# A change to a kernel

A Trainium2 kernel in raw Bass. Each change is traced through the code before it is run; then its result is given, and at the end why.

## The inputs

From the reference program:

~~~python
D_MODEL = 2048
BATCH = 1
SEQ = 512
DEPTH = 2
DEC_BATCH = 8
DEC_SEQ = 4
PAST_LEN = 2048
PAGE_SIZE = 128
N_A_LAYERS = DEPTH // 2
N_B_LAYERS = DEPTH - N_A_LAYERS
CONV_WIDTH = 3
CONV_DIM = D_MODEL
N_HEADS = 8
HEAD_DIM = D_MODEL // (2 * N_HEADS)
V_DIM = 2 * HEAD_DIM
QK_DIM = N_HEADS * 2 * HEAD_DIM
ATTN_DIM = N_HEADS * V_DIM
ROT_DIM = HEAD_DIM // 4
ROPE_THETA = 500000.0
Q_BLOCK = 128
EPS = 1e-6
LAMBDA_INITS = tuple(0.8 - 0.6 * math.exp(-0.3 * (N_A_LAYERS + j)) for j in range(N_B_LAYERS))
kernel_name = 'yoco_shortconv_diffattn_step'
_drawn_inputs = setup_inputs
def setup_inputs(seed: int = 0) -> dict:
    key = jax.random.key(seed)
    ks = jax.random.split(key, 20)
    f32 = jnp.float32
    n_pages = PAST_LEN // PAGE_SIZE
    n_used = DEC_BATCH * n_pages
    n_phys = n_used + max(1, n_used // 4)
    def nrm(k, shape, scale):
        return jax.random.normal(k, shape, f32) * scale
    def gain(k, shape):
        return 1.0 + 0.02 * jax.random.normal(k, shape, f32)
    page_table = jax.random.permutation(ks[0], n_phys)[:n_used].reshape(DEC_BATCH, n_pages).astype(jnp.int32)
    return {
        'x_prompt': nrm(ks[1], (BATCH, SEQ, D_MODEL), 1.0),
        'x_sample': nrm(ks[2], (DEC_BATCH, DEC_SEQ, D_MODEL), 1.0),
        'state_conv': nrm(ks[3], (N_A_LAYERS, DEC_BATCH, CONV_WIDTH - 1, CONV_DIM), 1.0),
        'cache_k': nrm(ks[4], (n_phys, PAGE_SIZE, N_HEADS, 2, HEAD_DIM), 1.0),
        'cache_v': nrm(ks[5], (n_phys, PAGE_SIZE, N_HEADS, V_DIM), 1.0),
        'page_table': page_table,
        'norm_a': gain(ks[6], (N_A_LAYERS, D_MODEL)),
        'w_in_a': nrm(ks[7], (N_A_LAYERS, D_MODEL, 4 * CONV_DIM), D_MODEL ** -0.5),
        'conv_w': nrm(ks[8], (N_A_LAYERS, CONV_WIDTH, CONV_DIM), CONV_WIDTH ** -0.5),
        'w_out_a': nrm(ks[9], (N_A_LAYERS, CONV_DIM, D_MODEL), CONV_DIM ** -0.5),
        'norm_kv': gain(ks[10], (D_MODEL,)),
        'w_kv': nrm(ks[11], (D_MODEL, QK_DIM + ATTN_DIM), D_MODEL ** -0.5),
        'k_norm': gain(ks[12], (HEAD_DIM,)),
        'norm_b': gain(ks[13], (N_B_LAYERS, D_MODEL)),
        'w_in_b': nrm(ks[14], (N_B_LAYERS, D_MODEL, QK_DIM + ATTN_DIM), D_MODEL ** -0.5),
        'q_norm': gain(ks[15], (N_B_LAYERS, HEAD_DIM)),
        'lam': nrm(ks[16], (N_B_LAYERS, 4, HEAD_DIM), 0.1),
        'subln_w': gain(ks[17], (N_B_LAYERS, V_DIM)),
        'w_out_b': nrm(ks[18], (N_B_LAYERS, ATTN_DIM, D_MODEL), ATTN_DIM ** -0.5),
    }
def setup_inputs(seed=0):
    import zlib
    import numpy as np
    out = dict(_drawn_inputs(seed))
    spreads = {}
    factors = {'norm_kv': 2.833, 'k_norm': 3.044, 'norm_b': 5.992, 'q_norm': 8.0, 'subln_w': 8.0}
    for name, (base, spread) in spreads.items():
        noise = np.random.default_rng([zlib.crc32(name.encode()), seed]).standard_normal(out[name].shape)
        drawn = base * np.exp(spread * noise) if base else spread * noise
        out[name] = __import__('jax').numpy.asarray(drawn.astype(out[name].dtype))
    for name, factor in factors.items():
        out[name] = (out[name] * factor).astype(out[name].dtype)
    return out
~~~

## The kernel

This version passes the check below. Parts that the changes do not touch are left out, as marked.

~~~python
import math
from contextlib import ExitStack
import concourse.bass as bass
from concourse import mybir
F32 = mybir.dt.float32
F32R = mybir.dt.float32r
I32 = mybir.dt.int32
ALU = mybir.AluOpType
ACT = mybir.ActivationFunctionType
AX = mybir.AxisListType
ds = bass.ds
P = 128
D = 2048
KT = D // P
SEQ = 512
NSEQ, NEW = 8, 4
CONV = 3
H = 8
# ... lines 19 to 24 left out
G = 2
GP = SEQ // G
GS = NSEQ * NEW // G
GT = GP + GS
T = G * GT
TT = SEQ // P
# ... lines 31 to 36 left out
GA, GKV, GB, CW, KN_, QN_, SUB, LAM = 0, 16, 32, 48, 96, 97, 98, 100
# ... lines 38 to 42 left out
    def __init__(self, eng, sem, base=0):
        self.eng, self.sem, self.base, self.n = eng, sem, base, 0
# ... lines 45 to 48 left out
def after(eng, sem, n):
    if n > 0:
        eng.wait_ge(sem, n)
# ... lines 52 to 74 left out
def rsqrt(act, step, at, total, n, m, out, out_squared=None):
    act.activation(out, total, ACT.Ln, bias=m.EPSC[0:total.shape[0], 0:1], scale=1.0 / n).then_inc(step, 1)
    act.wait_ge(step, at + 1)
# ... lines 78 to 101 left out
    m.RS = sb("rs", [P, T])
# ... lines 103 to 106 left out
    m.PS = ctx.enter_context(nc.psum_tensor("psum", [P, 8, 512], F32))
    return m
def read_inputs(nc, m, d, st, following):
    with ExitStack() as ctx:
        def sb(name, shape, dt=F32):
            return ctx.enter_context(nc.sbuf_tensor(name, shape, dt))
        def sem(name):
            return new_sem(nc, m, name)
# ... lines 115 to 132 left out
        def _(sp):
            rows = [(GA, d["norm_a"].rearrange("l (k p) -> (l k) p", p=P), 16),
# ... lines 135 to 141 left out
            sp.dma_start(xs[:, :, :], d["x_sample"].rearrange("(g b) t c -> (b t) g c", g=G)).then_inc(small_in, 16)
# ... lines 143 to 146 left out
            for at, src, n in rows:
                sp.dma_start(prow[at:at + n, :], src).then_inc(par_in, 16)
# ... lines 149 to 169 left out
        def _(act):
            for k in range(KT):
# ... lines 172 to 174 left out
                act.activation(grouped(m.XH[:, k * T:(k + 1) * T]), xt, ACT.Copy).then_inc(xh_ready, 1)
# ... lines 176 to 183 left out
            act.activation(m.WH[0][:, :], m.RAW[0][:, :], ACT.Copy).then_inc(hi_ready, 1)
        @block.vector
        def _(dve):
# ... lines 187 to 199 left out
            dve.tensor_copy(st.STATE[:, :], m.PS[:, 5, 0:KT * GS]).then_inc(dve_step, 1)
# ... lines 201 to 232 left out
def conv_in(nc, m, d, st, following):
    cols = CONV_IN_COLS
    NB = 4 * KT
    with ExitStack() as ctx:
        def sb(name, shape, dt=F32):
            return ctx.enter_context(nc.sbuf_tensor(name, shape, dt))
        def sem(name):
            return new_sem(nc, m, name)
        raw = m.RAW
        at = T + KT * GS
# ... lines 243 to 289 left out
        def _(act):
            def split_hi(j, p):
                if isinstance(j, int) and j * 4 + p == NB:
                    act.wait_ge(raw_in[0], 16 * (NB // 2 + 1))
                else:
                    act.wait_ge(scaled, j * 4 + (p + 1))
                act.wait_ge(block_done, j * 4 + (p + 1))
                act.activation(m.WH[p % 2][:, :], raw[p % 2][:, :], ACT.Copy).then_inc(hi_ready, 1)
            def body(j):
# ... lines 299 to 304 left out
                act.activation(lastr[:, :], m.PS[0:18, 6, 0:P], ACT.Copy).then_inc(lr_ready, 1)
# ... lines 306 to 312 left out
                act.activation(st.YH[:, ds(j * T, T)], zs[:, :], ACT.Copy).then_inc(yh_ready, 1)
# ... lines 314 to 320 left out
        def _(dve):
# ... lines 322 to 327 left out
            def split_lo(j, p):
                dve.wait_ge(hi_ready, j * 4 + (p + 1))
                dve.wait_ge(block_done, j * 4 + (p + 1))
                dve.tensor_tensor(m.WL[p % 2][:, :], raw[p % 2][:, :], m.WH[p % 2][:, :].bitcast(F32),
                                  ALU.subtract).then_inc(lo_ready, 1)
# ... lines 333 to 403 left out
def conv_out(nc, m, d, st, following):
    with ExitStack() as ctx:
        def sb(name, shape, dt=F32):
            return ctx.enter_context(nc.sbuf_tensor(name, shape, dt))
        def sem(name):
            return new_sem(nc, m, name)
# ... lines 410 to 450 left out
        def _(act):
            def split_hi(j, s):
                if isinstance(j, int) and j + s == KT:
                    act.wait_ge(scaled, 1)
                else:
                    act.wait_ge(raw_in[s % 2], j * 8 + 16 * (s // 2 + 1))
                act.wait_ge(block_done, j + (s + 1))
                act.activation(m.WH[s % 2][:, :], raw[s % 2][:, :], ACT.Copy).then_inc(hi_ready, 1)
            def body(j):
                for s in range(2):
                    split_hi(j, s + 1)
                    act.wait_ge(x1_ready, j + (s + 1))
                    act.activation(m.XH[:, ds((j + s) * T, T)], x1[s][:, :], ACT.Copy).then_inc(xh_ready, 1)
# ... lines 464 to 479 left out
        def _(dve):
            dve.sem_inc(lo_ready, SLOTS + 1)
            dve.sem_inc(x1_split, 1)
            def split_lo(j, s):
                dve.wait_ge(hi_ready, j + (s + 1))
                dve.wait_ge(block_done, j + (s + 1))
                dve.tensor_tensor(m.WL[s % 2][:, :], raw[s % 2][:, :], m.WH[s % 2][:, :].bitcast(F32),
                                  ALU.subtract).then_inc(lo_ready, 1)
# ... lines 488 to 525 left out
NT = G * GS
SMALL = 5
KINDS = "qzkv"
# ... lines 529 to 531 left out
GRP = 4
NG = NPG // GRP
TURN = 32
HALF = D // 2
QUAD = HALF // 2
UNITS = NSEQ * 2 * NG * 2
FIRST_UNIT_STEP = KT + 2
# ... lines 539 to 544 left out
def units_of(n):
    at = n - FIRST_UNIT_STEP
    if not 0 <= at < len(UNITS_IN_STEP):
        return {}
    first, many = sum(UNITS_IN_STEP[:at]), UNITS_IN_STEP[at]
# ... lines 550 to 552 left out
def moves_in(half):
    unit = 8 * half + 9
    if unit >= UNITS:
# ... lines 556 to 558 left out
class Softmax:
    def __init__(self, nc, m, d, st):
        def sem(name):
            return new_sem(nc, m, name)
        def work(n, rows=P):
            self.at += n
            return m.WORK[0:rows, self.at - n:self.at]
        self.m, self.d, self.st, self.at = m, d, st, 0
# ... lines 567 to 573 left out
        assert self.at <= 6 * T
# ... lines 575 to 603 left out
    def load(self, act, i, half_out):
        if i < NSEQ:
            after(act, self.wt_ready, i)
            act.wait_ge(half_out, 32 * (i + 1))
# ... lines 608 to 612 left out
    def group_new(self, act, i):
# ... lines 614 to 617 left out
        for c in range(4):
            at = slice(c * 2 * NEW, (c + 1) * 2 * NEW)
            ins = act.activation(self.wtn4[i % 2][c * 32:(c + 1) * 32, at], self.wtn[:, at], ACT.Copy)
# ... lines 621 to 650 left out
    def weights(self, dve, i):
# ... lines 652 to 656 left out
        inv4 = inv.rearrange("p (h c q) -> p h c q", h=H, c=2)
# ... lines 658 to 662 left out
        new4 = self.new_of(i).rearrange("p (h c q) -> p h c q", h=H, c=2)
        dve.tensor_tensor(self.wtn.rearrange("p (h q) -> p h q", h=H), new4[:, :, 0, :], new4[:, :, 1, :], ALU.add)
# ... lines 665 to 688 left out
def project_and_score(nc, m, d, st, soft, block):
    N = len(KINDS) * KT
    two = Bag()
    with ExitStack() as ctx:
        def sb(name, shape, dt=F32):
            return ctx.enter_context(nc.sbuf_tensor(f"h_{name}", shape, dt))
        def sem(name):
            return new_sem(nc, m, f"h_{name}")
# ... lines 697 to 700 left out
        kth = [sb(f"keys_turned{f}", [P, GRP * QUAD]) for f in range(2)]
# ... lines 702 to 705 left out
        rows = sb("rows", [P, TT * P])
        srows = sb("srows", [GS, G * P])
        pair_in = [sem(f"pair_in{s}") for s in range(2)]
        tables_in, ids_in = sem("tables_in"), sem("ids_in")
        scaled, hi_ready, lo_ready = sem("scaled"), sem("hi_ready"), sem("lo_ready")
        block_done, evacuated = sem("block_done"), sem("evacuated")
# ... lines 712 to 718 stand in the diff
        blank, qblk_ready, kt_ready, unit_scored = sem("blank"), sem("qblk_ready"), sem("kt_ready"), sem("unit_scored")
        sct_ready, moved, half_out = sem("sct_ready"), sem("moved"), sem("half_out")
        psum = [m.PS[:, 2 * s:2 * s + 2, :] for s in range(2)]
        ROWS, SROWS, KEYS = 4, 5, [6, 7]
# ... lines 723 to 727 left out
        def turns(n):
# ... lines 729 to 731 left out
        def turns_before(n):
            return sum(turns(x) for x in range(n))
        def kept_before(n):
            return sum(kind_of(x) != "v" for x in range(n))
# ... lines 736 to 742 stand in the diff
        def columns(bufs, n):
            if n < 2:
                return tiles(bufs[0][:, n * D:(n + 1) * D])
# ... lines 746 to 749 left out
        def _(sp):
# ... lines 751 to 778 left out
            for n in range(N):
                if n % 2 == 0 and n and n + 2 < N:
# ... lines 781 to 785 left out
                for unit in units_of(n).values():
                    if unit % 2:
                        for _ in range(GRP):
                            if loaded < UNITS // 2 * GRP:
                                load_keys(loaded)
                                loaded += 1
            assert loaded == UNITS // 2 * GRP
# ... lines 793 to 799 left out
        def _(act):
# ... lines 801 to 803 left out
            out_s = {"k": d["new_k_sample"].rearrange("(g b) t h c d -> (b t) g (h c d)", g=G),
                     "v": d["new_v_sample"].rearrange("(g b) t h e -> (b t) g (h e)", g=G)}
            scratch = {"q": d["q_scratch"], "k": d["k_scratch"], "z": d["z_scratch"]}
            def scale_pair(p):
# ... lines 808 to 810 left out
                for k in range(KT):
                    wk = w[:, k * 2 * P:(k + 1) * 2 * P]
                    ins = act.activation(wk, wk, ACT.Copy, scale=m.PAR[:, gain + k:gain + k + 1])
                ins.then_inc(scaled, 1)
            def scale_second():
                for k in range(KT):
                    wk = m.RAW[1][:, k * P:(k + 1) * P]
                    ins = act.activation(wk, wk, ACT.Copy, scale=m.PAR[:, GB + k:GB + k + 1])
                ins.then_inc(scaled, 1)
            def split_hi(n):
                after(act, block_done, n - 1)
                act.wait_ge(scaled, n // 2 + 1)
                src = tiles(m.RAW[1]) if n == 1 else columns(m.PAIR_RAW, n)
                act.activation(tiles(m.WH[n % 2][:, :]), src, ACT.Copy).then_inc(hi_ready, 1)
            def store(n):
                s, kind, local = n % 2, kind_of(n), n % KT
                if kind != "v":
                    act.wait_ge(tile_ready, kept_before(n) + 1)
                    act.dma_start(scratch[kind][local].rearrange("p (g t) -> p g t", g=G),
# ... lines 830 to 843 stand in the diff
                s = n % 2
                act.wait_ge(evacuated, n + 1)
# ... lines 846 to 854 left out
            def lay_queries(half):
                i, hh = half // 2, half % 2
                after(act, unit_scored, (half - 1) * 2 * NG)
                act.wait_ge(tile_ready, KT)
                for b in range(P // TURN):
                    for c in range(4):
                        ins = act.activation(
# ... lines 862 to 864 left out
                            [:, hh * PART:(hh + 1) * PART, i * NEW:(i + 1) * NEW], ACT.Copy)
                ins.then_inc(qblk_ready, 1)
            def move_scores(half):
                act.wait_ge(sct_ready, 2 * (half + 1))
                after(act, half_out, 16 * half)
                for b in range(P // TURN):
                    for a in range(4):
                        ins = act.activation(
                            prh[b * TURN:(b + 1) * TURN, :].rearrange("p (x a q) -> p x a q", a=4, q=NEW)[:, :, a, :],
                            sct[a * TURN:(a + 1) * TURN, :].rearrange("p (x m) -> p x m", m=TURN)[:, :, b * NEW:(b + 1) * NEW],
                            ACT.Copy)
                ins.then_inc(moved, 1)
                act.wait_ge(moved, half + 1)
                act.dma_start(st.SCORES[half // 2][:, half % 2 * 512:(half % 2 + 1) * 512], prh[:, :]).then_inc(half_out, 16)
# ... lines 879 to 882 left out
            for n in range(N):
                if n >= 1:
                    square(n - 1)
                if n + 1 < N:
                    split_hi(n + 1)
                if n >= 3:
                    store(n - 3)
# ... lines 890 to 895 left out
                if n == SOFT_STEP:
                    act.wait_ge(tile_ready, 3 * KT)
                    soft.load(act, 0, half_out)
                if n == SOFT_STEP + 7:
                    soft.exp(act, 0)
                if n % 2 == 0 and n + 2 < N:
                    scale_pair(n // 2 + 1)
            soft.group_new(act, 0)
            soft.load(act, 1, half_out)
            two.store, two.move_scores = store, move_scores
        @block.vector
        def _(dve):
            chain = Chain(dve, dve_step)
            soft.chain = Chain(dve, soft.dve_soft)
            def split_lo(n):
                dve.wait_ge(hi_ready, n)
                src = tiles(m.RAW[1]) if n == 1 else columns(m.PAIR_RAW, n)
                dve.tensor_tensor(columns(m.PAIR_LO, n), src, tiles(m.WH[n % 2][:, :].bitcast(F32)), ALU.subtract).then_inc(lo_ready, 1)
            def evacuate(n):
                s = n % 2
                dve.wait_ge(block_done, n + 1)
                if kind_of(n) == "v":
                    after(dve, turned, turns_before(n - 1))
                    after(dve, scratch_out[s], 16 * kept_in_slot(n))
# ... lines 920 to 922 left out
            def finish(n):
# ... lines 924 to 929 left out
                after(dve, scratch_out[s], 16 * kept_in_slot(n))
                after(dve, turned, turns_before(n - 1))
# ... lines 932 to 946 left out
                dve.tensor_copy(keep[:, local * G * GS:(local + 1) * G * GS].rearrange("p (g t) -> p g t", g=G),
                                grouped(t[:, :])[:, :, GP:GT]).then_inc(tile_ready, 1)
            def turn_unit(u):
                after(dve, unit_scored, u - 1)
                for pair in range(GRP // 2):
# ... lines 952 to 955 left out
                    dve.transpose(kth[u % 2][:, pair * 2 * QUAD:(pair + 1) * 2 * QUAD].rearrange("p (s x) -> p s x", s=2),
# ... lines 957 to 960 left out
            def turn_scores(b):
                dve.wait_ge(unit_scored, 4 * b + 4)
# ... lines 963 to 967 left out
            split_lo(1)
            for n in range(N):
# ... lines 970 to 976 left out
                if n >= 1 and n + 1 < N:
                    split_lo(n + 1)
# ... lines 979 to 990 left out
                for at in "BCD":
                    if at in units:
                        turn_unit(units[at])
            turn_scores(UNITS // 4 - 1)
            dve.memset(m.PS[:, OUT, :], 0.0).then_inc(out_blank, 1)
            evacuate(N - 1)
        @block.tensor
        def _(pe):
            def hi_part(n, ks):
                for k in ks:
                    for x in (m.XH, m.XL):
                        for g in range(G):
# ... lines 1003 to 1019 left out
            def turn_tile(pe, n):
                if not turns(n):
# ... lines 1022 to 1027 left out
                after(pe, rows_ready, turns_before(n) * 2)
                for x in range(TT):
                    pe.transpose(m.PS[:, ROWS, x * P:(x + 1) * P],
                                 t[:, (x // 2) * GT + (x % 2) * P:(x // 2) * GT + (x % 2 + 1) * P], m.IDENT[:, :])
                for g in range(G):
                    last = pe.transpose(m.PS[0:GS, SROWS, g * P:(g + 1) * P], t[:, g * GT + GP:(g + 1) * GT], m.IDENT[:, :])
                last.then_inc(turned, 1)
            def score(u):
# ... lines 1036 to 1044 left out
                keys = kth[u % 2][:, :].rearrange("p (s x j) -> p s x j", s=GRP, j=TURN)
# ... lines 1046 to 1051 left out
                last.then_inc(unit_scored, 1)
            first, second = range(KT // 2), range(KT // 2, KT)
            for n in range(N):
# ... lines 1055 to 1065 left out
                if n >= SOFT_STEP:
                    pe.wait_ge(rows_ready, turns_before(n - 2) * 2)
# ... lines 1068 to 1094 left out
            two.turn_tile = turn_tile
    return two
def attend_and_project(nc, m, d, st, soft, two, block):
# ... lines 1098 to 1103 left out
    FIRST = H * HP
# ... lines 1105 to 1108 left out
    with ExitStack() as ctx:
        def sb(name, shape, dt=F32):
            return ctx.enter_context(nc.sbuf_tensor(name, shape, dt))
        def sem(name):
            return new_sem(nc, m, name)
# ... lines 1114 to 1131 left out
        pwt = sb("prompt_weights", [P, 2048])[:, :]
        ro = [early[:, 1024:1536]] * (H - 1) + [pwt[:, 1536:2048]]
        osq = [early[:, 0:1024]] * (H - 1) + [pwt[:, 0:1024]]
# ... lines 1135 to 1138 left out
        rows = after_heads[:, 2048:2048 + SEQ]
# ... lines 1140 to 1143 left out
        rlast, xs1, srows = wt[0][:, 0:H * NT], wt[1], pr[:, 512:1024]
# ... lines 1145 to 1147 left out
        turned, rows_ready, rows_out = sem("x2_turned"), sem("x2_rows_ready"), sem("x2_rows_out")
# ... lines 1149 to 1152 left out
        prompt_scored, prompt_maxed, prompt_exp, prompt_w = (sem("prompt_scored"), sem("prompt_maxed"), sem("prompt_exp"),
# ... lines 1154 to 1163 left out
        def rows_of(x):
            return TT - 1 - x
# ... lines 1166 to 1177 left out
        def _(sp):
            n_phys = d["cache_v"].shape[0]
            cache_v = d["cache_v"].rearrange("n p h e -> n p (h e)")
            wout = d["w_out_b"][0]
            def load_pair(p):
# ... lines 1183 to 1188 stand in the diff
                else:
                    after(sp, block_done, 2 * p - 2)
                sp.sem_inc(granted, 1)
                sp.dma_start(tiles(raw[p % 2]), wout.rearrange("(k p) n -> p k n", p=P)
                             [:, :, 2 * p * P:2 * (p + 1) * P]).then_inc(pair_in[p % 2], 16)
            def load_x(n):
                if n < 2:
                    sp.wait_ge(prompt_scored, H * TT)
                after(sp, x2_ready, n - 1)
                sp.sem_inc(granted, 1)
                sp.dma_start(xr[n % 2].rearrange("p (g t) -> p g t", g=G), grouped(d["x_scratch"][n])[:, :, 0:GP]).then_inc(x_in[n % 2], 16)
            def load_page(n):
# ... lines 1201 to 1205 left out
                if n < 4:
                    sp.wait_ge(two.kt_ready, 2 * UNITS - 5 + n // 2 * 4 + n % 2)
                elif n < NR:
                    sp.wait_ge(two.unit_scored, UNITS - 1)
# ... lines 1210 to 1227 left out
        def _(pool):
            def gate(r):
# ... lines 1230 to 1233 left out
                pool.wait_ge(normed, r + 1)
                pool.tensor_tensor(o, o, zh, ALU.mult).then_inc(y_ready, 1)
                pool.wait_ge(yh_ready, r + 1)
# ... lines 1237 to 1243 stand in the diff
            for r in range(H):
                gate(r)
            pool.wait_ge(vnew_in, 64)
        @block.scalar
        def _(act):
            out_p = d["y_prompt"].rearrange("o (t p) c -> p (o t) c", p=P)
            out_s = d["y_sample"].rearrange("b t c -> (b t) c")
            def take_rows(i):
                act.wait_ge(out_done, i + 1)
                after(act, o_turned, i)
                act.activation(osb[:, :], m.PS[:, OUT, :], ACT.Copy).then_inc(osb_ready, 1)
            def load_inner(r):
                if r >= H:
                    return
                after(act, o_done, r - 1)
                if r == 0:
# ... lines 1260 to 1266 stand in the diff
                    act.dma_start(dst[r % 2].rearrange("p (c t) -> p c t", c=2),
                                  src.rearrange("m p t -> p m t")[:, 2 * r:2 * r + 2, :]).then_inc(inner_in[r % 2], 16)
                act.dma_start(vh[r % 2].rearrange("p (t e) -> p t e", t=TT),
# ... lines 1270 to 1274 left out
            def prompt_exps(r, x):
                qb = rows_of(x)
                n = (qb + 1) * P
                act.wait_ge(prompt_maxed, r * TT + x + 1)
                for c in range(2):
                    act.activation(pp[x % 2][:, c * SEQ:c * SEQ + n], m.PS[:, score_bank(x) + c, 0:n], ACT.Exp, scale=SCALE,
                                   bias=pmx[:, c:c + 1], accum_out=pden[:, c:c + 1]).then_inc(prompt_exp, 1)
            def prompt_weights(r, x):
                qb = rows_of(x)
                act.wait_ge(prompt_turned, r * TT + x + 1)
                act.activation(pwt.rearrange("p (b t) -> p b t", b=TT)[:, 0:qb + 1, qb * P:(qb + 1) * P],
                               m.PS[:, PWT, 0:(qb + 1) * P].rearrange("p (b t) -> p b t", t=P), ACT.Copy).then_inc(prompt_wt, 1)
# ... lines 1287 to 1289 left out
            def norm_o(r):
                act.wait_ge(osq_sum, r + 1)
                after(act, y_ready, r)
                rsqrt(act, o_ln, r * 2, m.PS[:, TRN, :], VD, m, ro[r])
            def split_y(r):
                act.wait_ge(y_ready, r + 1)
                act.activation(yh[:, r * 2 * SEQ:(r + 1) * 2 * SEQ], o, ACT.Copy).then_inc(yh_ready, 1)
                if r + 1 < H:
                    load_gate(r + 1)
            def split_hi(n):
                if n < NP:
                    act.wait_ge(pair_in[n // 2 % 2], 16 * (n // 4 + 1))
                    after(act, block_done, n - 1)
                    act.activation(tiles(wh[n % 2][:, :]), columns(raw, n), ACT.Copy).then_inc(hi_ready, 1)
            def store(n):
                if n >= 0:
                    act.wait_ge(turned, n + 1)
                    after(act, rows_out, n * 16)
                    act.activation(rows, m.PS[:, BB + n % 2, :], ACT.Copy).then_inc(rows_ready, 1)
                    act.wait_ge(rows_ready, n + 1)
                    act.dma_start(out_p[:, :, n * P:(n + 1) * P], rows.rearrange("p (t c) -> p t c", t=TT)).then_inc(rows_out, 16)
            def head_step(r, j):
# ... lines 1312 to 1327 stand in the diff
                        square_o(H - 1)
                        norm_o(H - 1)
                    split_hi(n + 1)
                if j == 1 and n == 0:
                    split_y(H - 1)
                if j == 2:
                    store(n - 1)
            def seq_step(i, p):
# ... lines 1336 to 1338 left out
                    soft.exp(act, i + 1)
                if p == 13 and i + 1 < NSEQ:
# ... lines 1341 to 1361 stand in the diff
            take_rows(NSEQ - 1)
            act.wait_ge(v_used, NV)
            for g in range(G):
                act.dma_start(xs1.rearrange("p (m g t) -> p m g t", m=KT, g=G)[:, :, g, :],
                              d["x_scratch"].rearrange("m p (g t) -> p m g t", g=G)[:, :, g, GP:GT]).then_inc(xs1_in, 16)
# ... lines 1367 to 1371 left out
            rsqrt(act, fin_r, 0, m.PS[:, OUT, 0:H * NT], VD, m, rlast)
# ... lines 1373 to 1375 left out
            store(NP - 1)
            act.wait_ge(s_copied, 1)
            for c in range(4):
                act.dma_start(out_s[:, c * 512:(c + 1) * 512], srows[c * B:(c + 1) * B, :]).then_inc(s_out, 16)
            act.wait_ge(rows_out, 16 * NP)
            act.wait_ge(s_out, 64)
        @block.vector
        def _(dve):
# ... lines 1384 to 1391 left out
            def prompt_max(r, x):
                qb = rows_of(x)
                n, s = (qb + 1) * P, score_bank(x)
                dve.wait_ge(prompt_scored, r * TT + x + 1)
                for c in range(2):
                    dg = m.PS[:, s + c, qb * P:n]
                    ins = dve.tensor_tensor(dg, dg, mask_diag, ALU.add)
                prompt.link(ins)
                prompt.link(dve.tensor_reduce(pmx, m.PS[:, s:s + 2, 0:n], AX.X, ALU.max))
                dve.tensor_scalar(pmx, pmx, -SCALE, None, ALU.mult).then_inc(prompt_maxed, 1)
            def prompt_mix(r, x):
                n, w = (rows_of(x) + 1) * P, pp[x % 2]
                dve.wait_ge(prompt_exp, r * (2 * TT) + (2 * x + 2))
                prompt.link(dve.reciprocal(pinv, pden))
                prompt.link(dve.tensor_scalar(w[:, SEQ:SEQ + n], w[:, SEQ:SEQ + n], pinv[:, 1:2], m.NLAM[:, 0:1],
                                              ALU.mult, ALU.mult))
                dve.scalar_tensor_tensor(out=w[:, 0:n], in0=w[:, 0:n], scalar=pinv[:, 0:1], in1=w[:, SEQ:SEQ + n],
                                         op0=ALU.mult, op1=ALU.add).then_inc(prompt_w, 1)
# ... lines 1410 to 1413 left out
            def split_lo(n):
                if n < NP:
                    dve.wait_ge(hi_ready, n + 1)
                    dve.tensor_tensor(columns(lo, n), columns(raw, n), tiles(wh[n % 2][:, :].bitcast(F32)), ALU.subtract).then_inc(lo_ready, 1)
            def add_x(n):
                if n >= 0:
                    dve.wait_ge(block_done, n + 1)
                    dve.wait_ge(x_in[n % 2], 16 * (n // 2 + 1))
                    after(dve, turned, n - 1)
# ... lines 1423 to 1437 stand in the diff
                        take_o(H - 1)
                    add_x(n - 1)
                if j == 1:
                    split_lo(n + 1)
            def seq_step(i, p):
                if p == 2 and i:
                    take_out(i - 1)
                if i + 1 < NSEQ:
# ... lines 1446 to 1450 left out
                        soft.shift(dve, i + 1)
                    if p == 9:
# ... lines 1453 to 1464 stand in the diff
            block_step(DONE, 0)
            take_out(NSEQ - 1)
# ... lines 1467 to 1469 left out
            o4 = ost[:, :].rearrange("p (h e t) -> p h e t", h=H, e=2)
            z4 = st.ZS[:, :].rearrange("p (h e t) -> p h e t", h=H, e=2)
            r3 = rlast.rearrange("p (h t) -> p h t", h=H)
# ... lines 1473 to 1480 left out
            dve.tensor_copy(srows, m.PS[:, SOUT, :]).then_inc(s_copied, 1)
        @block.tensor
        def _(pe):
# ... lines 1484 to 1487 left out
            def project(n, part, parts):
                for at in range(part * NM // parts, (part + 1) * NM // parts):
                    low, k, x = ORDER[at]
                    if at == 0:
                        pe.wait_ge(hi_ready, n + 1)
                        if n < 2:
                            pe.wait_ge(o_taken, H)
                            pe.wait_ge(yl_ready, H - 1)
                        else:
                            pe.wait_ge(x2_ready, n - 1)
                    if at == 2 * early:
                        pe.wait_ge(lo_ready, n + 1)
                    if at == 3 * early and n == 0:
                        pe.wait_ge(yl_ready, H)
                    w = columns(lo, n)[:, k, :] if low else wh[n % 2][:, k * P:(k + 1) * P]
                    last = pe.matmul(m.PS[:, A + n % 2, :], w, (yh, yl)[x][:, k * SEQ:(k + 1) * SEQ], start=(at == 0),
                                     stop=(at == NM - 1), skip_group_check=True)
                if part == parts - 1:
                    last.then_inc(block_done, 1)
            def turn_x2(n):
                if n >= 0:
                    pe.wait_ge(x2_ready, n + 1)
                    after(pe, rows_ready, n - 1)
                    for t in range(TT):
                        last = pe.transpose(m.PS[:, BB + n % 2, t * P:(t + 1) * P], x2[n % 2][:, t * P:(t + 1) * P], m.IDENT[:, :])
                    last.then_inc(turned, 1)
            def turn_rows(i):
                pe.wait_ge(osb_ready, i + 1)
                after(pe, out_taken, i)
                after(pe, o_ln, 2 * min((i + 1) * NPG // HP, H) - 1)
                for t in range(4):
                    last = pe.transpose(m.PS[:, TRN, t * P:(t + 1) * P], osb[:, t * P:(t + 1) * P], m.IDENT[:, :])
                last.then_inc(o_turned, 1)
            def prompt_scores(r, x):
# ... lines 1522 to 1528 stand in the diff
                    after(pe, o_taken, r)
                else:
                    pe.wait_ge(prompt_exp, r * (2 * TT) + 2 * (x - 1))
                for c in range(2):
                    last = pe.matmul(m.PS[:, score_bank(x) + c, 0:(qb + 1) * P], qh[r % 2][:, c * SEQ + qb * P:c * SEQ + (qb + 1) * P],
                                     kh[r % 2][:, c * SEQ:c * SEQ + (qb + 1) * P], start=True, stop=True)
                last.then_inc(prompt_scored, 1)
            def prompt_turn(r, x):
                qb = rows_of(x)
                pe.wait_ge(prompt_w, r * TT + x + 1)
                after(pe, prompt_wt, r * TT + x)
                if r == 0 and x == 0:
                    pe.wait_ge(two.rows_ready, 2 * two.turns)
                for kb in range(qb + 1):
                    last = pe.transpose(m.PS[:, PWT, kb * P:(kb + 1) * P], pp[x % 2][:, kb * P:(kb + 1) * P], m.IDENT[:, :])
                last.then_inc(prompt_turned, 1)
            def prompt_out(r):
                pe.wait_ge(prompt_wt, r * TT + TT)
                for e in range(2):
                    for kb in range(TT):
                        last = pe.matmul(m.PS[:, A + e, kb * P:SEQ], vh[r % 2][:, kb * VD + e * P:kb * VD + (e + 1) * P],
                                         pwt[:, kb * SEQ + kb * P:(kb + 1) * SEQ], start=(kb == 0), stop=(kb == TT - 1),
# ... lines 1551 to 1577 left out
            def use_tile(k):
                page_landed(pe, NV + k)
                for c in range(4):
                    last = pe.matmul(m.PS[c * B:(c + 1) * B, SOUT, :], st.ZS[:, k * NT:(k + 1) * NT],
                                     ring[(NV + k) % NR][:, c * 512:(c + 1) * 512], start=(k == 0), stop=False, skip_group_check=True)
# ... lines 1583 to 1592 stand in the diff
                if j in (4, 6):
# ... lines 1594 to 1599 stand in the diff
                if p == 1 and i:
                    turn_rows(i - 1)
                if i + 1 < NSEQ:
# ... lines 1603 to 1609 left out
                    use_new(i)
            pe.wait_ge(two.out_blank, 1)
            two.turn_tile(pe, two.N - 2)
# ... lines 1613 to 1624 stand in the diff
                        prompt_squares(H - 1)
                    project(n, q, BPS[n])
                    if q == 1:
# ... lines 1628 to 1635 left out
            for e in range(2):
                last = pe.matmul(m.PS[:, OUT, 0:H * NT], m.ONES[:, :],
                                 pr[:, 0:HC * NT].rearrange("p (h e t) -> p h e t", h=H, e=2)[:, :, e, :],
# ... lines 1639 to 1643 left out
            for n in range(DONE + 1, NP):
                for q in range(4):
# ... lines 1646 to 1648 left out
                    if used == 0:
                        pe.wait_ge(ys_ready, 2)
                        pe.wait_ge(prompt_wt, H * TT)
# ... lines 1652 to 1661 left out
def build(nc, d):
    with ExitStack() as ctx:
# ... lines 1664 to 1667 left out
        st.SCORES = nc.dram_tensor("score_scratch", (NSEQ, P, NPG * HC * NEW), F32, kind="Internal").ap()
        st.QS, st.KS, st.ZS = (ctx.enter_context(nc.sbuf_tensor(f"{name}_sample", [P, HC * G * GS], F32)) for name in "qkz")
        with ExitStack() as x:
# ... lines 1671 to 1673 left out
            with ExitStack() as a:
                st.RS2, st.STATE = m.WORK[:, 0:T], m.WORK[:, T:T + KT * GS]
                read_inputs(nc, m, d, st, (d["w_in_a"][0], CONV_IN_COLS[0:2]))
                st.YH = a.enter_context(nc.sbuf_tensor("y_hi", [P, KT * T], F32R))
                st.YL = a.enter_context(nc.sbuf_tensor("y_lo", [P, KT * T], F32R))
# ... lines 1679 to 1686 left out
            two = project_and_score(nc, m, d, st, soft, block)
        attend_and_project(nc, m, d, st, soft, two, block)
_INS = ['x_prompt', 'x_sample', 'state_conv', 'cache_k', 'cache_v', 'page_table', 'norm_a', 'w_in_a', 'conv_w',
        'w_out_a', 'norm_kv', 'w_kv', 'k_norm', 'norm_b', 'w_in_b', 'q_norm', 'lam', 'subln_w', 'w_out_b']
_OUTS = [('y_prompt', (1, SEQ, D)), ('y_sample', (NSEQ, NEW, D)), ('new_k_prompt', (1, SEQ, H, 2, HD)),
         ('new_v_prompt', (1, SEQ, H, VD)), ('new_conv_prompt', (1, 1, CONV - 1, D)),
         ('new_k_sample', (NSEQ, NEW, H, 2, HD)), ('new_v_sample', (NSEQ, NEW, H, VD)),
         ('new_conv_sample', (1, NSEQ, CONV - 1, D))]
def _rope_tables():
    import numpy as np
    inv = np.float32(THETA) ** (-np.arange(0, ROT, 2, dtype=np.float32) / np.float32(ROT))
    sample = PAST + np.tile(np.arange(NEW), NSEQ // G)
    pos = np.concatenate([np.concatenate([np.arange(g * GP, (g + 1) * GP), sample]) for g in range(G)])
# ... lines 1700 to 1725 left out
~~~

## The check

Each version is built for the chip and then run in the instruction-level simulator with its race detector on. The run must end, and the outputs must be finite and agree with the reference within bounds. A version can fail by a data race, a semaphore race, a deadlock, NaN or inf, wrong values, a read of memory that it has not written, or a refusal by the build. The simulator fills memory that was never written with NaN and refuses most reads of bytes that still belong to an earlier tile.

## Change 1, to the kernel above

~~~diff
--- before.py
+++ after.py
@@ -712,7 +712,7 @@
         sq_ready, summed, r_step, tile_ready = sem("sq_ready"), sem("summed"), sem("r_step"), sem("tile_ready")
         turned, rows_ready, granted, dve_step = sem("turned"), sem("rows_ready"), sem("granted"), sem("dve_step")
         scratch_out = [sem(f"scratch_out{s}") for s in range(2)]
-        rows_out = sem("rows_out")
+        rows_out, last_out = sem("rows_out"), sem("last_out")
         page_in = [sem(f"page_in{s}") for s in range(NRING)]
         blank_banks = sem("blank_banks")
         two.out_blank = out_blank = sem("out_blank")
@@ -736,7 +736,7 @@
         def kept_in_slot(n):
             return sum(kind_of(x) != "v" for x in range(n % 2, n, 2))
         two.N, two.kt_ready, two.unit_scored, two.block_done, two.evacuated = N, kt_ready, unit_scored, block_done, evacuated
-        two.half_out, two.rows_out, two.rows_ready, two.scratch_out = half_out, rows_out, rows_ready, scratch_out
+        two.half_out, two.rows_out, two.rows_ready, two.scratch_out, two.last_out = half_out, rows_out, rows_ready, scratch_out, last_out
         two.tile_ready = tile_ready
         two.kept = [kept_in_slot(N + s) for s in range(2)]
         two.turns = turns_before(N)
@@ -830,14 +830,20 @@
                                   grouped(tile[s][:, :])[:, :, 0:GP]).then_inc(scratch_out[s], 16)
                 if turns(n):
                     act.wait_ge(turned, turns_before(n) + 1)
-                    after(act, rows_out, turns_before(n) * 32)
-                    act.activation(rows[:, :], m.PS[:, ROWS, :], ACT.Copy).then_inc(rows_ready, 1)
-                    act.activation(srows[:, :], m.PS[0:GS, SROWS, 0:G * P], ACT.Copy).then_inc(rows_ready, 1)
+                    if n < N - 2:
+                        rp, rs, out = rows[:, :], srows[:, :], rows_out
+                        after(act, rows_out, turns_before(n) * 32)
+                    else:
+                        rp, rs = (kth[1][0:k, (n + 2 - N) * 768 + at:(n + 2 - N) * 768 + to] for k, at, to in ((P, 0, 512), (GS, 512, 768)))
+                        out = last_out
+                        act.wait_ge(unit_scored, UNITS)
+                    act.activation(rp, m.PS[:, ROWS, :], ACT.Copy).then_inc(rows_ready, 1)
+                    act.activation(rs, m.PS[0:GS, SROWS, 0:G * P], ACT.Copy).then_inc(rows_ready, 1)
                     act.wait_ge(rows_ready, turns_before(n) * 2 + 2)
                     act.dma_start(out_p[kind][:, :, local * P:(local + 1) * P],
-                                  rows[:, :].rearrange("p (t c) -> p t c", t=TT)).then_inc(rows_out, 16)
+                                  rp.rearrange("p (t c) -> p t c", t=TT)).then_inc(out, 16)
                     act.dma_start(out_s[kind][:, :, local * P:(local + 1) * P],
-                                  srows[:, :].rearrange("p (g c) -> p g c", g=G)).then_inc(rows_out, 16)
+                                  rs.rearrange("p (g c) -> p g c", g=G)).then_inc(out, 16)
             def square(n):
                 if kind_of(n) == "v":
                     return
@@ -1183,6 +1189,7 @@
                 if p == 0:
                     sp.wait_ge(two.unit_scored, UNITS)
                     sp.wait_ge(two.half_out, 32 * NSEQ)
+                    sp.wait_ge(two.last_out, 64)
                 elif p == 1:
                     sp.wait_ge(prompt_scored, H * TT)
                     sp.wait_ge(o_done, H - 1)
@@ -1237,7 +1244,8 @@
                 at = slice(r * 2 * SEQ, (r + 1) * 2 * SEQ)
                 pool.tensor_tensor(yl[:, at], o, yh[:, at].bitcast(F32), ALU.subtract).then_inc(yl_ready, 1)
             pool.wait_ge(two.evacuated, two.N)
-            pool.wait_ge(two.rows_out, 32 * two.turns)
+            pool.wait_ge(two.rows_out, 32 * (two.turns - 2))
+            pool.wait_ge(two.last_out, 64)
             for c in range(4):
                 pool.dma_start(vnew[c * B:(c + 1) * B, :],
                                d["new_v_sample"].rearrange("b t h e -> (b t) (h e)")[:, c * 512:(c + 1) * 512]).then_inc(vnew_in, 16)
@@ -1260,7 +1268,9 @@
                     act.wait_ge(two.block_done, two.N - 2)
                     for f in range(2):
                         act.wait_ge(two.scratch_out[f], 16 * two.kept[f])
-                    act.wait_ge(two.rows_out, 32 * (two.turns - KT + 2))
+                act.wait_ge(two.rows_out, 32 * (two.turns - KT + min(2 * r + 2, KT - 2)))
+                if r == H - 1:
+                    act.wait_ge(two.last_out, 64)
                 if r == 1:
                     act.wait_ge(two.block_done, two.N)
                 for dst, src in ((qh, d["q_scratch"]), (kh, d["k_scratch"])):
@@ -1312,16 +1322,23 @@
                 if j == 0 and r:
                     load_inner(r + 1)
                     square_o(r - 1)
-                    prompt_exps(r, 0)
-                if j == 1 and r:
-                    norm_o(r - 1)
-                if j in (2, 4, 6):
+                if j == 0 and r == H - 1:
+                    split_hi(0)
+                if j == 1:
+                    prompt_weights(r, 0)
+                    if r:
+                        norm_o(r - 1)
+                if j == 2:
+                    prompt_exps(r, 1)
+                if j in (4, 6):
                     prompt_weights(r, j // 2 - 1)
                     prompt_exps(r, j // 2)
                 if j == 5 and r:
                     split_y(r - 1)
                 if j == 7:
                     prompt_weights(r, 3)
+                if j == 8 and r + 1 < H:
+                    prompt_exps(r + 1, 0)
             def block_step(n, j):
                 if j == 0:
                     if n == 0:
@@ -1341,21 +1358,20 @@
                     soft.group_new(act, i + 1)
                     soft.load(act, i + 2, two.half_out)
             load_inner(0)
-            for b in range(two.N - 3, two.N):
-                two.store(b)
             two.move_scores(2 * NSEQ - 1)
+            two.store(two.N - 3)
+            two.store(two.N - 2)
             act.wait_ge(two.block_done, two.N)
             load_gate(0)
             prompt_exps(0, 0)
-            act.wait_ge(two.rows_out, 32 * two.turns)
+            two.store(two.N - 1)
             act.wait_ge(two.half_out, 32 * NSEQ)
+            act.wait_ge(two.rows_out, 32 * (two.turns - 2))
             load_inner(1)
             for v in range(NV):
                 r, j, n, q = place(v)
                 seq_step(v // NPG, v % NPG)
                 if r is not None:
-                    if r == H - 1 and j == 5:
-                        split_hi(0)
                     head_step(r, j)
                 else:
                     block_step(n, q)
@@ -1423,15 +1439,17 @@
                     dve.tensor_tensor(x2[n % 2], m.PS[:, A + n % 2, :], xr[n % 2], ALU.add).then_inc(x2_ready, 1)
             def head_step(r, j):
                 if j == 0:
+                    prompt_mix(r, 0)
                     if r:
                         take_o(r - 1)
-                    prompt_max(r, 0)
-                if j == 1:
-                    prompt_mix(r, 0)
+                if j == 1 and r == H - 1:
+                    split_lo(0)
                 if j in (2, 4, 6):
                     prompt_max(r, j // 2)
                 if j in (3, 5, 7):
                     prompt_mix(r, j // 2)
+                if j == 8 and r + 1 < H:
+                    prompt_max(r + 1, 0)
             def block_step(n, j):
                 if j == 0:
                     if n == 0:
@@ -1453,12 +1471,11 @@
                         soft.sum(dve, i + 1)
                     if p == 12:
                         soft.weights(dve, i + 1)
+            prompt_max(0, 0)
             for v in range(NV):
                 r, j, n, q = place(v)
                 if r is not None:
                     head_step(r, j)
-                    if r == H - 1 and j == 6:
-                        split_lo(0)
                 else:
                     block_step(n, q)
                 seq_step(v // NPG, v % NPG)
@@ -1522,7 +1539,7 @@
                 qb = rows_of(x)
                 if x == 0:
                     pe.wait_ge(inner_in[r % 2], 48 * (r // 2 + 1))
-                    after(pe, prompt_exp, r * (2 * TT))
+                    after(pe, prompt_exp, r * (2 * TT) - 2)
                     if r == 0:
                         pe.wait_ge(two.evacuated, two.N)
                 elif x == 1:
@@ -1583,10 +1600,12 @@
                 last.then_inc(v_used, 1)
             def head_step(r, j):
                 if j == 1:
+                    if r:
+                        prompt_turn(r, 0)
                     prompt_scores(r, 1)
                     if r:
                         prompt_squares(r - 1)
-                if j == 2:
+                if j == 2 and r == 0:
                     prompt_turn(r, 0)
                 if j in (3, 5):
                     prompt_scores(r, (j + 1) // 2)
@@ -1594,6 +1613,8 @@
                     prompt_turn(r, j // 2 - 1)
                 if j == 7:
                     prompt_turn(r, 3)
+                    if r + 1 < H:
+                        prompt_scores(r + 1, 0)
                 if j == 8:
                     prompt_out(r)
             def seq_step(i, p):
@@ -1613,12 +1634,11 @@
             for v in range(NV):
                 r, j, n, q = place(v)
                 if r is not None:
-                    if j == 0 and r:
-                        prompt_scores(r, 0)
                     use_page(v)
+                    if v == 0:
+                        prompt_scores(0, 0)
                     if v == 1:
                         two.turn_tile(pe, two.N - 1)
-                        prompt_scores(0, 0)
                     head_step(r, j)
                 else:
                     if n == 0 and q == 1:
~~~

### Trace

**1. The diff in order.**
- `last_out` is a new semaphore, exported through `two`.
- `store(n)` for `n` = 62, 63 stages into `kth[1]`, waits `unit_scored` UNITS, and increments `last_out`.
- `load_pair(0)` on SP and the Pool `vnew` loads gain a wait for `last_out` 64. Pool's `rows_out` wait drops to `turns - 2`.
- `load_inner(r)` waits on `rows_out` for every head and on `last_out` at `r == 7`.
- ACT `head_step` moves `prompt_exps(r, 0)` to j=8 of the head before, `prompt_weights(r, 0)` to j=1, and `split_hi(0)` to r=7, j=0.
- The ACT prologue puts `move_scores(15)` ahead of the stores and `store(63)` after `prompt_exps(0, 0)`.
- DVE moves `prompt_max(r+1, 0)` to j=8, `prompt_mix(r, 0)` to j=0, and `split_lo(0)` to r=7, j=1.
- PE moves `prompt_scores(r+1, 0)` to j=7, with bound `8(r+1) - 2`, and `prompt_turn(r, 0)` to j=1 for r>0.

**2. Staging ranges.** For n=62 the columns of `kth[1]` are 0:512 on 128 partitions and 512:768 on 16. For n=63 they are 768:1280 and 1280:1536. The width is `GRP * QUAD` = 4*512 = 2048, so all fit and are disjoint. Both are F32 SBUF outputs of an ACT copy from PSUM, starting at partition 0. The generator yields two items for `rp, rs`.

**3. Is `kth[1]` still being read?** It holds odd units, the last being UNITS-1. `act.wait_ge(unit_scored, UNITS)` follows its last PE read, and that read follows its DVE writes. The two DMAs leave after `wait_ge(rows_ready, turns_before(n) * 2 + 2)`, so both copies have finished.

**4. Semaphore counts.** k and v tiles turn, so `two.turns` is 32. `rows_out` now ends at 30*32 = 960, and 32*(32-2) = 960 matches. `last_out` gets four increments of 16, and every waiter asks for the full 64. The DMA page warns about partial sums of DMAs in flight. Each `rows_out` pair leaves only after the previous pair's full count, so a multiple of 32 means those pairs landed.

**5. Does each head read landed V rows?** Head r needs v tiles 2r and 2r+1, so 16+2r+2 turns. r=0: 32*(16+2) = 576. r=3: 32*(16+8) = 768. r=6: 32*(16+14) = 960. r=7 needs tiles 14 and 15, which go to `last_out`, and `if r == H - 1` waits 64. Every head is covered.

**6. Prologue, a possible cycle.** `move_scores(15)` needs `sct_ready` 32 from DVE's last `turn_scores`, which needs `unit_scored` UNITS. At n=63 PE asks for `turns_before(61)*2` = 58 rows, given by stores through n=60 inside the ACT loop, so nothing there waits for `store(61)`. DVE then clears OUT and evacuates 63, needing `turned` 30. PE turns tile 62 after 60 rows, from `store(61)`. ACT stores 62, then `prompt_exps(0, 0)` needs `prompt_max(0, 0)`, now ahead of the DVE loop, which needs `prompt_scores(0, 0)`, now at v=0. Only then does PE turn tile 63 at v=1, and `store(63)` waits for that. Moving the scores ahead of `turn_tile` is what keeps this acyclic.

**7. First head.** ACT at j=1 waits for `prompt_turned` 1. PE at j=1 issues `prompt_scores(0, 1)` without needing ACT's j=1. At j=2 it turns x=0 after `prompt_w` 1, which DVE's j=0 mix supplies, and after `two.rows_ready` 64, which `store(63)` supplied. No cycle.

**8. Middle head, r to r+1.** PE j=7 waits `prompt_exp` 8(r+1)-2, which is all exps through x=2, the last reader of the even score bank. For r=3 that is 30. ACT issued exps x=2 at j=4. x=1 alone waits `after(pe, o_taken, r)`, which fits the odd scores sharing bank A with `prompt_out`. The definition of `score_bank` is left out, so that the early scores survive `prompt_out` is read from this wait. DVE j=8 max, ACT j=8 exps, DVE j=0 mix and PE j=1 turn then form a forward chain.

**9. Single-copy buffers.**
- `pmx`: rewritten at j=8 after `prompt_mix(r, 3)` waited for the exps that read it.
- `pden`: rewritten by exps(r+1, 0) after ACT's `prompt_weights(r, 3)` waited `prompt_turned`, which follows `prompt_w`. Exps(r, 1) at j=2 is covered likewise by weights(r, 0) at j=1.
- `pp[0]`: last read by turn(r, 2), which ACT awaited at j=6.
- `pp[1]`: last read by turn(r-1, 3), awaited at j=7.
- `pwt`: read by `prompt_out(r-1)`. Turn(r, 0) comes later on PE, and the Trainium skill's TensorE page says matmuls complete in program order, so its semaphore covers that read.
- PWT bank: `after(pe, prompt_wt, r * TT + x)` still guards it.

**10. Later trips of a head.** PE scores x=2 need 8r+2 and x=3 need 8r+4; the latter is exps(r, 1) at ACT j=2. Turn(r, 1) at j=4 needs mix(r, 1) at DVE j=3. The last trip, r=7, is stopped by `r + 1 < H` on all three engines, while `load_inner(8)` returns at once.

**11. Earlier `split_hi(0)` and `split_lo(0)`.** ACT at r=7, j=0 now waits for `pair_in[0]`. SP's `load_pair(0)` needs `last_out` 64, which ACT produced before the loop. Its place among the page loads is left out; its waits are all prologue events, which suggests an early issue. `wh[0]` and `lo` are written at j=0 and j=1, while `early` holds the squares of head 6 until `prompt_squares(6)` at j=1. Whether those overlap is in omitted lines. At the old j=5 site `split_hi(0)` ran before `split_y(6)`, with no printed wait for Pool's use of the head-6 scale, so `wh[0]` did not rely on that. The squares region is not settled by that point.

**12. Reuse of `kth[1]` by the last phase.** Pair 0 and `vnew` wait for `last_out`. ACT's own wait at `load_inner(7)` precedes `split_hi(0)`, and `split_lo(0)` follows through `hi_ready`. Pages 4 to NR-1 wait `unit_scored` UNITS-1, which can free only `kth[0]`. Whether `pp`, written by `prompt_exps(0, 0)` while tile 62's DMA may read `kth[1]`, overlaps it is left out.

**13. Weighing.** No printed line gives a cycle, a wrong count or an unordered access. The riskiest new access is the staging in `kth[1]`, closed by `act.wait_ge(unit_scored, UNITS)` before it and the `last_out` 64 waits after it. What remains is address overlap in omitted allocations, where a data race would be the likely form. The forecast is a pass.

Verdict before the run: it passes the check (chance of passing: 71 in 100).

### Result

The version passed the check. It also gave the right result on a Trainium2 chip.

## Why change 1 passed

A near version failed with a semaphore race:

~~~text
SemaphoreRace: Activation (I-21206) waits for semaphore $196 h_rows_out >= 960, which can be met by Activation (I-21178) (incremented it to 944), Activation (I-21179) (incremented it to 960) and also by Activation (I-21197) (incremented it to 1008), Activation (I-21198) (incremented it to 1024): on hardware the wait may pass after either.
~~~

From that version to this one (the hunks that bear on the fault; one other is left out):

~~~diff
--- before.py
+++ after.py
@@ -713,5 +713,5 @@
         turned, rows_ready, granted, dve_step = sem("turned"), sem("rows_ready"), sem("granted"), sem("dve_step")
         scratch_out = [sem(f"scratch_out{s}") for s in range(2)]
-        rows_out = sem("rows_out")
+        rows_out, last_out = sem("rows_out"), sem("last_out")
         page_in = [sem(f"page_in{s}") for s in range(NRING)]
         blank_banks = sem("blank_banks")
@@ -832,8 +832,9 @@
                     act.wait_ge(turned, turns_before(n) + 1)
                     if n < N - 2:
-                        rp, rs = rows[:, :], srows[:, :]
+                        rp, rs, out = rows[:, :], srows[:, :], rows_out
                         after(act, rows_out, turns_before(n) * 32)
                     else:
                         rp, rs = (kth[1][0:k, (n + 2 - N) * 768 + at:(n + 2 - N) * 768 + to] for k, at, to in ((P, 0, 512), (GS, 512, 768)))
+                        out = last_out
                         act.wait_ge(unit_scored, UNITS)
                     act.activation(rp, m.PS[:, ROWS, :], ACT.Copy).then_inc(rows_ready, 1)
@@ -841,7 +842,7 @@
                     act.wait_ge(rows_ready, turns_before(n) * 2 + 2)
                     act.dma_start(out_p[kind][:, :, local * P:(local + 1) * P],
-                                  rp.rearrange("p (t c) -> p t c", t=TT)).then_inc(rows_out, 16)
+                                  rp.rearrange("p (t c) -> p t c", t=TT)).then_inc(out, 16)
                     act.dma_start(out_s[kind][:, :, local * P:(local + 1) * P],
-                                  rs.rearrange("p (g c) -> p g c", g=G)).then_inc(rows_out, 16)
+                                  rs.rearrange("p (g c) -> p g c", g=G)).then_inc(out, 16)
             def square(n):
                 if kind_of(n) == "v":
@@ -1189,5 +1190,5 @@
                     sp.wait_ge(two.unit_scored, UNITS)
                     sp.wait_ge(two.half_out, 32 * NSEQ)
-                    sp.wait_ge(two.rows_out, 32 * two.turns)
+                    sp.wait_ge(two.last_out, 64)
                 elif p == 1:
                     sp.wait_ge(prompt_scored, H * TT)
@@ -1244,5 +1245,6 @@
                 pool.tensor_tensor(yl[:, at], o, yh[:, at].bitcast(F32), ALU.subtract).then_inc(yl_ready, 1)
             pool.wait_ge(two.evacuated, two.N)
-            pool.wait_ge(two.rows_out, 32 * two.turns)
+            pool.wait_ge(two.rows_out, 32 * (two.turns - 2))
+            pool.wait_ge(two.last_out, 64)
             for c in range(4):
                 pool.dma_start(vnew[c * B:(c + 1) * B, :],
@@ -1267,5 +1269,7 @@
                     for f in range(2):
                         act.wait_ge(two.scratch_out[f], 16 * two.kept[f])
-                act.wait_ge(two.rows_out, 32 * (two.turns - KT + 2 * r + 2))
+                act.wait_ge(two.rows_out, 32 * (two.turns - KT + min(2 * r + 2, KT - 2)))
+                if r == H - 1:
+                    act.wait_ge(two.last_out, 64)
                 if r == 1:
                     act.wait_ge(two.block_done, two.N)
@@ -1363,6 +1367,6 @@
             two.store(two.N - 1)
             act.wait_ge(two.half_out, 32 * NSEQ)
+            act.wait_ge(two.rows_out, 32 * (two.turns - 2))
             load_inner(1)
-            act.wait_ge(two.rows_out, 32 * (two.turns - 2))
             for v in range(NV):
                 r, j, n, q = place(v)
~~~

The easiest place to break is the completion count of the output DMAs. `store(62)` and `store(63)` stage in `kth[1]`, so they skip `after(act, rows_out, turns_before(n) * 32)` and may be in flight with the pair from `store(61)`. The near version still counted all of them on `rows_out`. Its wait for 960 was meant for the pair counted to 944 and 960, but the pair counted to 1008 and 1024, which is `store(63)`, could also meet it. The waiting instruction is likely the `32 * (two.turns - 2)` wait before the loop.

The line that holds is `out = last_out`, used in both `.then_inc(out, 16)`. `rows_out` now ends at 30 * 32 = 960, and each pair on it starts after the previous pair's full count. `last_out` receives 4 * 16 = 64, and every wait on it asks for that total. `min(2 * r + 2, KT - 2)` caps head 7 at 960, with a separate wait for 64.

The rule comes from the message. The Trainium skill's DMA page supports it: with two DMAs in flight on one semaphore, early engine completions of the later one can fill the count before the earlier one has landed.

The trace in hindsight. The forecast was right. Step 4 decided it: 960 on `rows_out`, 64 on `last_out`, and gated pairs. Step 5's counts 576, 768 and 960 hold.

Step 6 is false in "Moving the scores ahead of `turn_tile` is what keeps this acyclic". The printed wait in `turn_tile` for tile 63 is `rows_ready` 2 * 31 = 62, which `store(62)` supplies before `prompt_exps(0, 0)`. On the printed lines the old order closes no cycle either; not run.

Step 8's bank sharing rested on an inference from a wait, and steps 11 and 12 left address overlaps to omitted lines. The pass shows no race there in the simulator; the chip run shows only a right result.

To carry over. When some DMAs stop waiting for earlier ones on the same semaphore, check each wait below that semaphore's final total, since the later DMAs may now meet it. A separate semaphore waited only at its full total avoids this.
